# A change to a kernel

A Trainium2 kernel in raw Bass. Each change is traced through the code before it is run; then its result is given, and at the end why.

## The inputs

From the reference program:

~~~python
D_MODEL = 2048
BATCH = 1
SEQ = 256
DEPTH = 2
CHUNK = 64
N_MIXERS = 2
N_ATTN_LAYERS = (DEPTH + 1) // 2
N_CONV_LAYERS = DEPTH // 2
HEAD_DIM = 64
N_Q_HEADS = D_MODEL // HEAD_DIM
N_KV_HEADS = 8
GROUPS = N_Q_HEADS // N_KV_HEADS
WINDOW = 128
WINDOW_CHUNKS = WINDOW // CHUNK
ROPE_THETA = 500000.0
ROT_DIM = HEAD_DIM // 4
ROT_HALF = ROT_DIM // 2
CONV_WIDTH = 31
D_FF = 5632
FFN_CONV_WIDTH = 3
LN_EPS = 1e-5
ALPHA = (2.0 * DEPTH) ** 0.25
BETA = (8.0 * DEPTH) ** -0.25
kernel_name = "hybrid_swa_sink_conformer_convffn_deepnorm"
_drawn_inputs = setup_inputs
def setup_inputs(seed: int = 0) -> dict:
    key = jax.random.key(seed)
    ks = jax.random.split(key, 20)
    f32 = jnp.float32
    d, hd = D_MODEL, N_Q_HEADS * HEAD_DIM
    kvd = N_KV_HEADS * HEAD_DIM
    def nrm(k, shape, scale):
        return jax.random.normal(k, shape, f32) * scale
    return {
        "x": jax.random.normal(ks[0], (BATCH, SEQ, d), f32),
        "attn_wq": nrm(ks[1], (N_ATTN_LAYERS, d, hd), d ** -0.5),
        "attn_wk": nrm(ks[2], (N_ATTN_LAYERS, d, kvd), d ** -0.5),
        "attn_wv": nrm(ks[3], (N_ATTN_LAYERS, d, kvd), d ** -0.5 * BETA),
        "attn_wo": nrm(ks[4], (N_ATTN_LAYERS, hd, d), hd ** -0.5 * BETA),
        "attn_sinks": nrm(ks[5], (N_ATTN_LAYERS, N_Q_HEADS), 0.5),
        "conv_w_in": nrm(ks[6], (N_CONV_LAYERS, d, 2 * d), d ** -0.5),
        "conv_dw": nrm(ks[7], (N_CONV_LAYERS, CONV_WIDTH, d), CONV_WIDTH ** -0.5),
        "conv_norm_g": 1.0 + nrm(ks[8], (N_CONV_LAYERS, d), 0.02),
        "conv_norm_b": nrm(ks[9], (N_CONV_LAYERS, d), 0.02),
        "conv_w_out": nrm(ks[10], (N_CONV_LAYERS, d, d), d ** -0.5 * BETA),
        "ffn_w_up": nrm(ks[11], (DEPTH, d, 2 * D_FF), d ** -0.5),
        "ffn_dw": nrm(ks[12], (DEPTH, FFN_CONV_WIDTH, 2 * D_FF), FFN_CONV_WIDTH ** -0.5),
        "ffn_w_down": nrm(ks[13], (DEPTH, D_FF, d), D_FF ** -0.5 * BETA),
        "norm_g": 1.0 + nrm(ks[14], (DEPTH, 2, d), 0.02),
        "norm_b": nrm(ks[15], (DEPTH, 2, d), 0.02),
    }
def setup_inputs(seed=0):
    import zlib
    import numpy as np
    out = dict(_drawn_inputs(seed))
    spreads = {}
    factors = {'attn_sinks': 199.414,
     'conv_norm_g': 69.848,
     'conv_norm_b': 67.961,
     'attn_wq': 3.494,
     'attn_wk': 3.481,
     'attn_wv': 2.712,
     'attn_wo': 2.69}
    for name, (base, spread) in spreads.items():
        noise = np.random.default_rng([zlib.crc32(name.encode()), seed]).standard_normal(out[name].shape)
        drawn = base * np.exp(spread * noise) if base else spread * noise
        out[name] = __import__('jax').numpy.asarray(drawn.astype(out[name].dtype))
    for name, factor in factors.items():
        out[name] = (out[name] * factor).astype(out[name].dtype)
    return out
~~~

## The kernel

This version passes the check below. Parts that the changes do not touch are left out, as marked.

~~~python
from contextlib import ExitStack
import numpy as np
import concourse.bass as bass
from concourse import mybir
ACT = mybir.ActivationFunctionType
ALU = mybir.AluOpType
AX = mybir.AxisListType
F32 = mybir.dt.float32
F32R = mybir.dt.float32r
P = 128
T = 256
TT = T // P
D = 2048
KD = D // P
F = 5632
KF = F // P
HD = 64
NH = D // HD
NKV = 8
GR = NH // NKV
# ... lines 21 to 24 left out
CW = 31
FW = 3
DEPTH = 2
# ... lines 28 to 30 left out
BANK = 512
RING = 4
CE = 1024
HALF = D // 2
MASKED = -1e38
TURN = {}
# ... lines 37 to 40 left out
    TURN[_name] = _t
# ... lines 42 to 45 left out
def trunk(nc, x_in, wq, wk, wv, wo, sinks, w_in, conv_dw, conv_g, conv_b, w_out, w_up, ffn_dw, w_down,
          norm_g, norm_b, rope, out):
    with ExitStack() as ctx:
        sem_count = [0]
        def sem(name):
            sem_count[0] += 1
            return ctx.enter_context(nc.semaphore(name))
# ... lines 53 to 56 left out
        def at(name, shape, dt, offset):
# ... lines 58 to 67 left out
        xT = put("xT", [P, KD, 2 * T], F32R)
        HT_AT = place[0]
        hT = put("hT", [P, KF, 2 * T], F32R)
        raw = put("raw", [P, RING, CE], F32)
        w_hi = put("w_hi", [P, RING, CE], F32R)
        w_lo = put("w_lo", [P, RING, CE], F32R)
        ident = put("ident", [P, P], F32)
        norm_cols = put("norm_cols", [P, 2 * 2 * DEPTH, KD], F32)
# ... lines 76 to 86 left out
        turned = put("turned", [P, 2, 2, T], F32)
# ... lines 88 to 114 left out
        ps = ctx.enter_context(nc.psum_tensor("ps", [P, 8, BANK], F32))
        raw_landed = [sem(f"raw_landed{s}") for s in range(RING)]
        hi_ready, lo_ready, chunks_done = sem("hi_ready"), sem("lo_ready"), sem("chunks_done")
# ... lines 118 to 125 left out
        w_view = {
            "wk": wk[0].rearrange("(k p) c -> p k c", p=P), "wv": wv[0].rearrange("(k p) c -> p k c", p=P),
            "wq": wq[0].rearrange("(k p) c -> p k c", p=P), "wo": wo[0].rearrange("(k p) c -> p k c", p=P),
            "w_out": w_out[0].rearrange("(k p) c -> p k c", p=P),
            "w_in": w_in[0].rearrange("(k p) (s c) -> p k s c", p=P, s=2),
# ... lines 131 to 134 left out
        def load(sp, turn, slot, sources):
            if not (isinstance(turn, int) and turn == 0):
                sp.wait_ge(lo_ready, turn * RING + (slot + 1 - RING))
            for i, source in enumerate(sources):
                to = raw[:, slot, i * (CE // 2):(i + 1) * (CE // 2)]
                if len(source.shape) == 3:
                    to = to.rearrange("p (a c) -> p a c", a=2)
                sp.dma_start(to, source).then_inc(raw_landed[slot], 16)
        def round_hi(a, turn, slot):
            a.wait_ge(raw_landed[slot], turn * 32 + 32)
            if not (isinstance(turn, int) and turn == 0):
                a.wait_ge(chunks_done, turn * RING + (slot + 1 - RING))
# ... lines 147 to 153 stand in the diff
            for s in slots:
                (round_hi if eng is SPLIT["act"] else take_lo)(eng, turn, s)
        def split_turns(eng, first, n):
            if n == 1:
                splits(eng, first)
            elif n > 1:
                with eng.Fori(0, n) as r:
                    splits(eng, r + first)
        def rows_chunk(pe, turn, slot, src, parts, first, last, bank_free=None, bank_done=None):
            pe.wait_ge(lo_ready, turn * RING + (slot + 1))
            for n, (bank, tok, products) in enumerate(parts):
                if first and bank_free is not None:
                    bank_free(n)
                for j, (k, col) in enumerate(products):
                    hi = src[:, k, tok * P:(tok + 1) * P]
                    lo = src[:, k, T + tok * P:T + (tok + 1) * P]
                    wh = w_hi[:, slot, col:col + BANK]
                    wl = w_lo[:, slot, col:col + BANK]
                    nc.tensor.matmul(ps[:, bank, :], hi, wh, start=(first and j == 0), stop=False)
                    nc.tensor.matmul(ps[:, bank, :], hi, wl, start=False, stop=False)
                    mm = nc.tensor.matmul(ps[:, bank, :], lo, wh, start=False,
                                          stop=(last and j == len(products) - 1))
# ... lines 176 to 212 stand in the diff
                    v = w_view[name]
                    load(sp, g * 2 + (TURN[name] + j // RING), j % RING,
                         [v[:, 2 * j:2 * j + 2, s, bass.ds(g * 256, 256)] for s in range(2)])
        def half_loads(sp, name, kt):
            with sp.Fori(0, 2) as h:
                for k in range(kt):
                    v = w_view[name]
                    load(sp, h * (kt // RING) + (TURN[name] + k // RING), k % RING,
                         [v[:, k, bass.ds(h * HALF + n * BANK, BANK)] for n in range(2)])
        def half_loads_k(sp, name, kt):
            with sp.Fori(0, 2) as h:
                with sp.Fori(0, kt // RING) as r:
                    for s in range(RING):
                        v = w_down[int(name[-1])]
                        rowsv = v[bass.ds(r * (RING * P) + s * P, P), bass.ds(h * HALF, HALF)]
                        load(sp, h * (kt // RING) + r + TURN[name], s,
                             [rowsv[:, n * BANK:(n + 1) * BANK] for n in range(2)])
        class Norm:
            def __init__(self, n):
                self.n = n
                self.bank_done = sem(f"bank_done{n}")
                self.summed = sem(f"summed{n}")
                self.stats = sem(f"stats{n}")
                self.small = sem(f"small{n}")
# ... lines 237 to 243 stand in the diff
        res = sem("residual")
        class Group:
            def __init__(self, n):
                self.free = sem(f"acc_free{n}")
# ... lines 248 to 251 left out
                self.hi = sem(f"hT_hi{n}")
                self.lo = sem(f"hT_lo{n}")
        ffn = [Group("_up0"), Group("_up1")]
# ... lines 255 to 286 stand in the diff
                    tap = ffn_taps[:, l, FW - 1 - j, bass.ds(g * 2 + (side * KF + m), 1)]
                    if j == 0:
                        v.wait_ge(s.free, g * 2 + (side + 1 + 4))
                        if n == 0:
                            v.wait_ge(s.act, g + 1)
                            v.wait_ge(s.gated, g + 1)
                        nc.vector.tensor_scalar(conv[:, side, m], up[:, side, m], tap, None, ALU.mult
                                                ).then_inc(s.taps, 1)
                    else:
                        v.wait_ge(s.taps, g * NT + (4 * j - 2 + n))
# ... lines 297 to 312 stand in the diff
            for side in range(2):
                a.wait_ge(s.free, g * 2 + (side + 1 + 2))
                nc.scalar.activation(cross[:, side], ps[:, 4 * b + 2 * side:4 * b + 2 * side + 2, T:2 * T],
                                     ACT.Copy).then_inc(s.cross, 1)
            a.wait_ge(s.free, g * 2 + 6)
            a.wait_ge(glu_done, g + 1)
            nc.scalar.activation(act[:], up[:, 1], ACT.Sigmoid).then_inc(s.act, 1)
        def cin_glu(v, g, b):
            s = cin
# ... lines 322 to 325 left out
            v.wait_ge(s.free, g * 2 + 6)
            v.wait_ge(s.taps, g * (2 * CW) + 1)
            nc.vector.tensor_tensor(glu[:, :, CW - 1:], up[:, 0], act[:], ALU.mult).then_inc(glu_done, 1)
        def cin_tap(v, g, j):
            s = cin
            for m in range(2):
# ... lines 332 to 334 left out
                if j == 0:
                    v.wait_ge(glu_done, g + 2)
                    nc.vector.tensor_scalar(o, i, tap, None, ALU.mult).then_inc(s.taps, 1)
# ... lines 338 to 341 left out
        def bank_complete(v, s, name, kt, h, b):
            if b < 3:
                v.wait_ge(s.bank_done, 3 * h + b + 1)
            else:
                v.wait_ge(chunks_done, TURN[name] * RING + kt * (h + 1))
        def add_residual(v, n, name, kt, h):
            s = norms[n]
            for b in range(4):
# ... lines 350 to 352 left out
                nc.vector.scalar_tensor_tensor(out=cols, in0=cols, scalar=ALPHA, in1=ps[:, b, :],
                                               op0=ALU.mult, op1=ALU.add).then_inc(s.summed, 1)
# ... lines 355 to 357 left out
        def stat(v, s, h, b):
            tok, c = b // 2, h * 2 + b % 2
            v.wait_ge(s.summed, 4 * h + b + 2)
            nc.vector.bn_stats(stats[:, tok, c, :], x[:, tok, c * BANK:(c + 1) * BANK]).then_inc(s.stats, 1)
        def deviation(v, small, std_sem, stats_sem, n_stats, step=0):
# ... lines 363 to 366 left out
            nc.vector.tensor_scalar(var_eps[:], mv[:, :, 1], EPS, None, ALU.add).then_inc(small, 1)
# ... lines 368 to 370 left out
            nc.vector.tensor_tensor(newton[:, 0], rstd[:, 1], rstd[:, 1], ALU.mult).then_inc(small, 1)
            v.wait_ge(small, 5)
            nc.vector.tensor_tensor(newton[:, 1], newton[:, 0], var_eps[:], ALU.mult).then_inc(small, 1)
            v.wait_ge(small, 6)
            nc.vector.tensor_scalar(newton[:, 2], newton[:, 1], -0.5, 1.5, ALU.mult, ALU.add).then_inc(small, 1)
            v.wait_ge(small, 7)
            nc.vector.tensor_tensor(rstd[:, 0], rstd[:, 1], newton[:, 2], ALU.mult).then_inc(small, 1)
# ... lines 378 to 381 left out
        def centre(v, n):
            s = norms[n]
            for c in range(4):
                for tok in range(TT):
                    cols = x[:, tok, c * BANK:(c + 1) * BANK]
                    nc.vector.tensor_scalar(cols, cols, mv[:, tok, 0:1], rstd[:, 0, tok:tok + 1],
# ... lines 388 to 398 stand in the diff
                    k = 2 * j + kk
# ... lines 400 to 433 stand in the diff
            for tok in range(TT):
                cols = x[:, tok, c * BANK:(c + 1) * BANK]
                nc.vector.tensor_tensor(cols, cols, rows[:, 0, c * BANK:(c + 1) * BANK], ALU.mult
                                        ).then_inc(res, 1)
            for tok in range(TT):
                cols = x[:, tok, c * BANK:(c + 1) * BANK]
# ... lines 440 to 463 stand in the diff
        exp_done, den_step, norm_done = sem("exp_done"), sem("den_step"), sem("norm_done")
        pT_turned, pT_ready, o_done, o_hi, o_lo = (sem("pT_turned"), sem("pT_ready"), sem("o_done"), sem("o_hi"),
                                                   sem("o_lo"))
# ... lines 467 to 469 left out
        def psum_scores(u):
            t = UNITS[u][1]
            b = 2 * (u % 2)
            v = ps[:, b:b + 1 + t, :]
            return v.rearrange("p b (g k) -> p (b g) k", k=width(t))
        def rotate(v, view, tok, i):
            h = view.shape[1]
            c = rope_sb[:, tok, 0:ROT].unsqueeze(1).broadcast_to([P, h, ROT])
            s = rope_sb[:, tok, ROT:2 * ROT].unsqueeze(1).broadcast_to([P, h, ROT])
# ... lines 479 to 481 left out
            nc.vector.tensor_tensor(rot[:, 0, 0:h], view[:, :, 0:ROT], c, ALU.mult).then_inc(rot_step, 1)
            nc.vector.tensor_tensor(rot[:, 1, 0:h, 0:RH], view[:, :, RH:ROT], s[:, :, 0:RH], ALU.mult
# ... lines 484 to 495 left out
        c_bcast, c_scaled, c_norm, c_silu, s_hi, s_lo = (sem("c_bcast"), sem("c_scaled"), sem("c_norm"),
                                                         sem("c_silu"), sem("s_hi"), sem("s_lo"))
# ... lines 498 to 524 left out
        def _(pool):
# ... lines 526 to 541 left out
            for n, name in ((0, "down0"), (1, "w_out"), (2, "down1")):
                pool.wait_ge(chunks_done, TURN[name] * RING)
# ... lines 544 to 549 stand in the diff
        @block.scalar
        def _(a):
            SPLIT["act"] = a
            for s in (ffn[0].act, ffn[0].hi, ffn[1].act, ffn[1].hi, cin.act):
                a.sem_inc(s, 1)
            for j in range(KD // 2):
                a.wait_ge(x_turned, j + 1)
                nc.scalar.activation(xT[:, 2 * j:2 * j + 2, 0:T],
                                     ps[:, j % 4, :].rearrange("p (k t) -> p k t", k=2), ACT.Copy
# ... lines 559 to 561 left out
            for t in range(1, TURN["wq"] + 1):
                if t == TURN["wq"]:
                    splits(a, t, range(RING - 1))
                    for tok in range(TT):
                        if tok == 0:
                            a.wait_ge(kv_bank_done, 2)
                        else:
                            a.wait_ge(chunks_done, TURN["wq"] * RING)
                        nc.scalar.activation(v_tok[:, tok], ps[:, 2 + tok, :], ACT.Copy).then_inc(v_copied, 1)
                    splits(a, t, [RING - 1])
                else:
                    splits(a, t)
                    if t == TURN["wv"]:
                        for tok in range(TT):
                            if tok == 0:
                                a.wait_ge(kv_bank_done, 1)
# ... lines 578 to 584 stand in the diff
                        a.wait_ge(q_bank_done, 3 * h + b + 1)
                    else:
                        a.wait_ge(chunks_done, TURN["wq"] * RING + KD * (h + 1))
# ... lines 588 to 593 stand in the diff
                if i < 2:
                    to = kT[:, :, i * P:(i + 1) * P]
# ... lines 596 to 599 left out
                nc.scalar.activation(to, ps[:, 4 + i % 4, :].rearrange("p (g t) -> p g t", g=4), ACT.Copy
                                     ).then_inc(qk_ready, 1)
            def exps(u):
# ... lines 603 to 606 left out
                for g in range(GR):
                    nc.scalar.activation(probs[:, u % 2, g, 0:width(t)], scores[:, u % 2, g, 0:width(t)],
                                         ACT.Exp, bias=smalls[:, u % 2, 2, g:g + 1],
# ... lines 610 to 612 left out
            for u, (n, t) in enumerate(UNITS):
# ... lines 614 to 619 left out
                nc.scalar.activation(probsT[:, u % 2, 0:b, :],
                                     ps[:, 4:5 + t, :].rearrange("p b (g q) -> p (b g) q", q=P), ACT.Copy
                                     ).then_inc(pT_ready, 1)
                a.wait_ge(o_done, u + 1)
                nc.scalar.activation(hT[:, 2 * n:2 * n + 2, t * P:(t + 1) * P],
# ... lines 625 to 648 stand in the diff
                    g = pair * 2 + b
                    splits(a, g * 2 + (t0 + 1))
                    splits(a, g * 2 + (t0 + 2), range(RING - 1))
                    cin_act(a, g, b, t0)
                    splits(a, g * 2 + (t0 + 2), [RING - 1])
            root(a, c_small, c_std)
            for j in range(KD // 2):
                a.wait_ge(c_norm, j + 1)
                for kk in range(2):
                    k = 2 * j + kk
                    if j >= 1:
                        a.wait_ge(s_lo, j)
                    nc.scalar.activation(silu_out[:, kk], conv_out[:, k], ACT.Silu, bias=conv_cols[:, 1, k:k + 1],
                                         scale=conv_cols[:, 0, k:k + 1]).then_inc(c_silu, 1)
                a.wait_ge(c_silu, 2 * j + 2)
# ... lines 664 to 673 stand in the diff
                      glu_done, norms[0].summed, norms[1].summed, norms[2].summed, norms[3].summed):
                v.sem_inc(s, 1)
            nc.vector.memset(mask[:], MASKED).then_inc(mask_made, 1)
            v.wait_ge(mask_made, 1)
            for part, lo, hi in ((0, 0, CHUNK), (64, 0, P), (0, P + CHUNK, P + 3 * CHUNK), (64, 2 * P, 2 * P + P)):
                nc.vector.memset(mask[part:part + CHUNK, lo:hi], 0.0).then_inc(mask_made, 1)
            for j in range(KD // 2):
                v.wait_ge(x_hi, j + 1)
                nc.vector.tensor_tensor(xT[:, 2 * j:2 * j + 2, T:2 * T],
                                        ps[:, j % 4, :].rearrange("p (k t) -> p k t", k=2),
                                        xT[:, 2 * j:2 * j + 2, 0:T].bitcast(F32), ALU.subtract).then_inc(x_lo, 1)
                if j < RING:
                    take_lo(v, 0, j)
            v.wait_ge(vectors_turned, 4)
            nc.vector.tensor_copy(norm_cols[:].rearrange("p a t -> p (a t)"), ps[:, 4, 0:P]).then_inc(vectors_ready, 1)
            nc.vector.tensor_copy(conv_cols[:].rearrange("p a t -> p (a t)"), ps[:, 4, P:P + 2 * KD]
                                  ).then_inc(vectors_ready, 1)
            for l in range(DEPTH):
                nc.vector.tensor_copy(ffn_taps[:, l].rearrange("p j t -> p (j t)"), ps[:, 5 + l, 0:FW * 2 * KF]
                                      ).then_inc(vectors_ready, 1)
            nc.vector.tensor_copy(conv_taps[:].rearrange("p t j -> p (t j)"), ps[:, 7, 0:KD * CW]
                                  ).then_inc(vectors_ready, 1)
            split_turns_from = 1
            for t in range(1, TURN["wq"] + 1):
                splits(v, t, range(RING - 1))
                if t == TURN["wv"] + 1:
                    v.wait_ge(rope_landed, 16)
# ... lines 701 to 710 stand in the diff
                w = width(t)
                sm = smalls[:, u % 2]
# ... lines 713 to 716 left out
                m = mask[:, t * P:t * P + w].unsqueeze(1).broadcast_to([P, GR, w])
                nc.vector.scalar_tensor_tensor(out=scores[:, u % 2, :, 0:w], in0=psum_scores(u), scalar=SCALE,
                                               in1=m, op0=ALU.mult, op1=ALU.add).then_inc(sc_masked, 1)
# ... lines 720 to 728 left out
                nc.vector.tensor_scalar(sm[:, 2], sm[:, 1], -1.0, None, ALU.mult).then_inc(neg_max, 1)
            def normalise(u):
# ... lines 731 to 733 left out
                nc.vector.tensor_tensor(sm[:, 6], sm[:, 4], sm[:, 5], ALU.add).then_inc(den_step, 1)
# ... lines 735 to 739 left out
                for g in range(GR):
                    p = probs[:, u % 2, g, 0:width(t)]
                    nc.vector.tensor_scalar(p, p, sm[:, 7, g:g + 1], None, ALU.mult).then_inc(norm_done, 1)
# ... lines 743 to 745 left out
            for u, (n, t) in enumerate(UNITS):
# ... lines 747 to 749 left out
                v.wait_ge(o_hi, u + 1)
                nc.vector.tensor_tensor(hT[:, 2 * n:2 * n + 2, T + t * P:T + (t + 1) * P],
# ... lines 752 to 797 stand in the diff
                nc.vector.bn_stats(stats[:, tok, c, :], ps[:, i, :]).then_inc(c_stats, 1)
            deviation(v, c_small, c_std, c_stats, 8)
            nc.vector.tensor_tensor(newton[:, 0], mv[:, :, 0], rstd[:, 0], ALU.mult).then_inc(c_small, 1)
            v.wait_ge(c_small, 9)
            nc.vector.tensor_scalar(shift[:], newton[:, 0], -1.0, None, ALU.mult).then_inc(c_shift, 1)
# ... lines 803 to 812 stand in the diff
                if j + 1 < KD // 2:
                    c_step(j + 1)
# ... lines 815 to 825 stand in the diff
        @block.tensor
        def _(pe):
# ... lines 828 to 835 left out
            nc.tensor.transpose(ps[:, 4, 0:P], norm_rows[:], ident[:])
            nc.tensor.transpose(ps[:, 4, P:P + 2 * KD], convn_rows[:], ident[0:2 * KD, 0:2 * KD]
                                ).then_inc(vectors_turned, 1)
            for l in range(DEPTH):
                for j in range(FW):
                    mm = nc.tensor.transpose(ps[:, 5 + l, j * 2 * KF:(j + 1) * 2 * KF], tap_rows[:, l, j, :],
                                             ident[0:2 * KF, 0:2 * KF])
                mm.then_inc(vectors_turned, 1)
            for t in range(KD):
                mm = nc.tensor.transpose(ps[:, 7, t * CW:(t + 1) * CW], dw_rows[:, t * P:(t + 1) * P],
                                         ident[0:CW, 0:CW])
            mm.then_inc(vectors_turned, 1)
# ... lines 848 to 855 left out
            with pe.Fori(0, 2) as h:
                for k in range(KD):
                    turn = h * (KD // RING) + (TURN["wq"] + k // RING)
# ... lines 859 to 862 left out
            for i in range(10):
# ... lines 864 to 866 left out
                for j in range(4):
                    if i < 2:
                        src = k_tok[:, i, j * P:(j + 1) * P]
                    else:
                        h, b = (i - 2) // 4, (i - 2) % 4
                        tok, kv = b // 2, 2 * h + b % 2
                        src = q_tok[:, tok, kv, j].rearrange("p e d -> p (e d)")
                    mm = nc.tensor.transpose(ps[:, 4 + i % 4, j * P:(j + 1) * P], src, ident[:])
                mm.then_inc(qk_turned, 1)
            pe.wait_ge(qk_ready, 10)
            def score(u):
# ... lines 878 to 883 left out
                for g in range(GR):
                    mm = nc.tensor.matmul(o[:, g, :], qT[64 * e:64 * e + 64, i * GR + g, t * P:(t + 1) * P],
                                          kT[64 * e:64 * e + 64, i, 0:w], start=True, stop=True)
                mm.then_inc(sc_done, 1)
            score(0)
            score(1)
            for u, (n, t) in enumerate(UNITS):
# ... lines 891 to 893 left out
                pt = ps[:, 4:5 + t, :].rearrange("p b (g q) -> p (b g) q", q=P)
                for g in range(GR):
                    for kb in range(t + 1):
                        mm = nc.tensor.transpose(pt[:, g * (t + 1) + kb, :], probs[:, u % 2, g, kb * P:(kb + 1) * P],
                                                 ident[:])
                mm.then_inc(pT_turned, 1)
# ... lines 900 to 904 left out
                for g in range(GR):
                    r = 64 * (g % 2)
                    o = ps[r:r + 64, 6 + u % 2, (g // 2) * P:(g // 2 + 1) * P]
                    for kb in range(t + 1):
                        mm = nc.tensor.matmul(o, v_tok[:, kb, n * HD:(n + 1) * HD],
                                              probsT[:, u % 2, g * (t + 1) + kb, :], start=(kb == 0), stop=(kb == t))
# ... lines 911 to 924 stand in the diff
                    pe.wait_ge(cin.taps, (2 * c + 2) * 2 * CW + 1)
                if i == 0:
                    pe.wait_ge(cin.free, 4 + KD)
                for j in range(4):
                    mm = nc.tensor.transpose(ps[:, i, j * P:(j + 1) * P],
                                             conv_out[:, 4 * c + j, tok * P:(tok + 1) * P], ident[:])
                mm.then_inc(c_turned, 1)
# ... lines 932 to 948 stand in the diff
        "conv_norm_b", "conv_w_out", "ffn_w_up", "ffn_dw", "ffn_w_down", "norm_g", "norm_b"]
def rope_table():
# ... lines 951 to 973 left out
~~~

## The check

Each version is built for the chip and then run in the instruction-level simulator with its race detector on. The run must end, and the outputs must be finite and agree with the reference within bounds. A version can fail by a data race, a semaphore race, a deadlock, NaN or inf, wrong values, a read of memory that it has not written, or a refusal by the build. The simulator fills memory that was never written with NaN and refuses most reads of bytes that still belong to an earlier tile. The race detector takes semaphore waits and drains, with what follows from them, as order. Queue order serves between TensorE's matmuls and transposes, except in the row-tile case below; on another engine it does not order a compute instruction's write after an earlier compute instruction's read, whatever the distance. It also counts as data races, when nothing orders them, two engines on one PSUM bank and 32-partition quadrant, reads included; two matmuls from different row tiles of one tiling mode into one bank and quadrant; and two Pool instructions in which different Q7 cores both read or both write the same 16 partitions, the cores being counted from each operand's start partition. A wait on an engine's compute instruction covers its earlier compute instructions. Most reads of SBUF or PSUM bytes last written under another tensor's name are refused, padding included.

## Change 1, to the kernel above

~~~diff
--- before.py
+++ after.py
@@ -147,7 +147,7 @@
             nc.scalar.activation(w_hi[:, slot, :], raw[:, slot, :], ACT.Copy).then_inc(hi_ready, 1)
         def take_lo(v, turn, slot):
             v.wait_ge(hi_ready, turn * RING + (slot + 1))
-            nc.vector.tensor_tensor(w_lo[:, slot, :], raw[:, slot, :], w_hi[:, slot, :].bitcast(F32),
+            v.tensor_tensor(w_lo[:, slot, :], raw[:, slot, :], w_hi[:, slot, :].bitcast(F32),
                                     ALU.subtract).then_inc(lo_ready, 1)
         SPLIT = {}
         def splits(eng, turn, slots=range(RING)):
@@ -176,37 +176,45 @@
                 if last and n < len(parts) - 1:
                     mm.then_inc(bank_done, 1)
             mm.then_inc(chunks_done, 1)
-        def halves(pe, name, src, kt, free, done):
+        def halves(pe, name, src, kt, free, done, src_ready=None):
             with pe.Fori(0, 2) as h:
                 for k in range(kt):
                     turn = h * (kt // RING) + (TURN[name] + k // RING)
                     parts = [(tok * 2 + n, tok, [(k, n * BANK)]) for tok in range(TT) for n in range(2)]
+                    if src_ready is not None and k % 2 == 0:
+                        pe.wait_ge(src_ready[0], k // 2 + 1 + src_ready[1])
                     rows_chunk(pe, turn, k % RING, src, parts, k == 0, k == kt - 1,
                                lambda b: pe.wait_ge(free, h * (b + 1) + 1), done)
-        def groups(pe, name, n_groups, free):
-            with pe.Fori(0, n_groups // 2) as pair:
+        def groups(pe, name, n_groups, free, before):
+            def group(pair, b, before=None):
+                for j in range(KD // 2):
+                    slot = j % RING
+                    turn = pair * 4 + (TURN[name] + 2 * b + j // RING)
+                    if j == 0:
+                        pe.wait_ge(free, pair * 4 + (2 * b + 2))
+                    if before is not None:
+                        before(j)
+                    pe.wait_ge(lo_ready, turn * RING + (slot + 1))
+                    for m in range(4):
+                        for kk in range(2):
+                            k = 2 * j + kk
+                            bank = 4 * b + m
+                            col = (m // 2) * 512 + kk * 256 + (m % 2) * P
+                            def low():
+                                nc.tensor.matmul(ps[:, bank, 0:T], w_lo[:, slot, col:col + P], xT[:, k, 0:T],
+                                                 start=False, stop=False, skip_group_check=True)
+                            if k > 0:
+                                low()
+                            mm = nc.tensor.matmul(ps[:, bank, :], w_hi[:, slot, col:col + P], xT[:, k, :],
+                                                  start=(k == 0), stop=(k == KD - 1), skip_group_check=True)
+                            if k == 0:
+                                low()
+                    mm.then_inc(chunks_done, 1)
+            group(0, 0, before)
+            group(0, 1)
+            with pe.Fori(1, n_groups // 2) as pair:
                 for b in range(2):
-                    for j in range(KD // 2):
-                        slot = j % RING
-                        turn = pair * 4 + (TURN[name] + 2 * b + j // RING)
-                        if j == 0:
-                            pe.wait_ge(free, pair * 4 + (2 * b + 2))
-                        pe.wait_ge(lo_ready, turn * RING + (slot + 1))
-                        for m in range(4):
-                            for kk in range(2):
-                                k = 2 * j + kk
-                                bank = 4 * b + m
-                                col = (m // 2) * 512 + kk * 256 + (m % 2) * P
-                                def low():
-                                    nc.tensor.matmul(ps[:, bank, 0:T], w_lo[:, slot, col:col + P], xT[:, k, 0:T],
-                                                     start=False, stop=False, skip_group_check=True)
-                                if k > 0:
-                                    low()
-                                mm = nc.tensor.matmul(ps[:, bank, :], w_hi[:, slot, col:col + P], xT[:, k, :],
-                                                      start=(k == 0), stop=(k == KD - 1), skip_group_check=True)
-                                if k == 0:
-                                    low()
-                        mm.then_inc(chunks_done, 1)
+                    group(pair, b)
         def group_loads(sp, name, n_groups):
             with sp.Fori(0, n_groups) as g:
                 for j in range(KD // 2):
@@ -237,7 +245,7 @@
                 self.std = sem(f"std{n}")
                 self.centred = sem(f"centred{n}")
                 self.turned = sem(f"turned{n}")
-                self.affine = sem(f"affine{n}")
+                self.affine_v, self.affine_a = sem(f"affine_v{n}"), sem(f"affine_a{n}")
                 self.hi = sem(f"xT_hi{n}")
                 self.lo = sem(f"xT_lo{n}")
         norms = [Norm(n) for n in range(4)]
@@ -255,32 +263,38 @@
         cin = Group("_in")
         glu_done, pads_made = sem("glu_done"), sem("pads_made")
         NT = 4 * FW
-        def ffn_act_1(a, l, g, b, turn0):
+        def ffn_act(a, l, g, b, t0):
             s = ffn[l]
-            a.wait_ge(chunks_done, (turn0 + g * 2 + 2) * RING)
+            turn = g * 2 + t0
+            a.wait_ge(chunks_done, (turn + 2) * RING)
             for side in range(2):
                 a.wait_ge(s.free, g * 2 + (side + 1 + 2))
                 nc.scalar.activation(cross[:, side], ps[:, 4 * b + 2 * side:4 * b + 2 * side + 2, T:2 * T],
                                      ACT.Copy).then_inc(s.cross, 1)
-        def ffn_act_2(a, l, g):
-            s = ffn[l]
+            splits(a, turn + 2, [3])
+            splits(a, turn + 3, [0])
             a.wait_ge(s.taps, (g + 1) * NT + 1)
             a.wait_ge(s.gated, g + 1)
             nc.scalar.activation(act[:], conv[:, 0], ACT.Silu).then_inc(s.act, 1)
+            splits(a, turn + 3, [1])
             a.wait_ge(s.gated, g + 2)
             nc.scalar.activation(hT[:, bass.ds(g * 2, 2), 0:T], up[:, 0], ACT.Copy).then_inc(s.hi, 1)
+            splits(a, turn + 3, [2, 3])
+            splits(a, turn + 4, [0, 1, 2])
         def add_cross(v, s, g, b):
             for side in range(2):
                 v.wait_ge(s.cross, g * 2 + (side + 1))
                 nc.vector.tensor_tensor(up[:, side], cross[:, side],
                                         ps[:, 4 * b + 2 * side:4 * b + 2 * side + 2, 0:T], ALU.add
                                         ).then_inc(s.free, 1)
-        def ffn_dve_1(v, l, g, b):
+        def ffn_dve(v, l, g, b, t0):
+            turn = g * 2 + t0
             s = ffn[l]
             v.wait_ge(s.hi, g + 1)
             v.wait_ge(s.lo, g + 1)
             v.wait_ge(s.taps, g * NT + 1)
             add_cross(v, s, g, b)
+            splits(v, turn + 2, [3])
             tiles = [(side, m) for side in range(2) for m in range(2)]
             for j in range(FW):
                 for n, (side, m) in enumerate(tiles):
@@ -297,16 +311,18 @@
                         nc.vector.scalar_tensor_tensor(
                             out=conv[:, side, m, j:T], in0=up[:, side, m, 0:T - j], scalar=tap,
                             in1=conv[:, side, m, j:T], op0=ALU.mult, op1=ALU.add).then_inc(s.taps, 1)
-        def ffn_dve_2(v, l, g):
-            s = ffn[l]
+            splits(v, turn + 3, [0])
             v.wait_ge(s.act, g + 2)
             v.wait_ge(s.taps, (g + 1) * NT + 1)
             nc.vector.tensor_tensor(up[:, 0], act[:], conv[:, 1], ALU.mult).then_inc(s.gated, 1)
+            splits(v, turn + 3, [1])
             v.wait_ge(s.gated, g + 2)
             v.wait_ge(s.hi, g + 2)
             h = hT[:, bass.ds(g * 2, 2), :]
             nc.vector.tensor_tensor(h[:, :, T:2 * T], up[:, 0], h[:, :, 0:T].bitcast(F32), ALU.subtract
                                     ).then_inc(s.lo, 1)
+            splits(v, turn + 3, [2, 3])
+            splits(v, turn + 4, [0, 1, 2])
         def cin_act(a, g, b, turn0):
             s = cin
             a.wait_ge(chunks_done, (turn0 + g * 2 + 2) * RING)
@@ -388,11 +404,16 @@
                                             ALU.subtract, ALU.mult).then_inc(s.centred, 1)
         def turn_pe(pe, n):
             s = norms[n]
-            for j in range(KD // 2):
+            def job(j):
                 pe.wait_ge(s.centred, 2 * (j // 2 + 1))
                 if j >= 4:
-                    pe.wait_ge(s.affine, 2 * (j - 3))
+                    pe.wait_ge((s.affine_v, s.affine_a)[j % 2], 2 * ((j - 4) // 2) + 2)
                 turn_job(pe, 4 + j % 4, j).then_inc(s.turned, 1)
+            def before(c):
+                for j in (range(4) if c == 0 else range(2 * c + 2, 2 * c + 4) if c < 3 else []):
+                    job(j)
+                pe.wait_ge(s.lo, c + 1)
+            return before
         def turn_job(pe, bank, j):
             for kk in range(2):
                 for tok in range(TT):
@@ -400,34 +421,44 @@
                     mm = nc.tensor.transpose(ps[:, bank, kk * T + tok * P:kk * T + (tok + 1) * P],
                                              x[:, tok, k * P:(k + 1) * P], ident[:])
             return mm
-        def turn_dve(v, n):
+        def affine(eng, n, j):
             s = norms[n]
-            def affine(j):
-                v.wait_ge(s.turned, j + 1)
-                if j >= 2:
-                    v.wait_ge(s.hi, j - 1)
-                    v.wait_ge(s.lo, j - 1)
-                for kk in range(2):
-                    k = 2 * j + kk
-                    nc.vector.tensor_scalar(turned[:, j % 2, kk], ps[:, 4 + j % 4, kk * T:(kk + 1) * T],
-                                            norm_cols[:, n, k:k + 1], norm_cols[:, 4 + n, k:k + 1],
-                                            ALU.mult, ALU.add).then_inc(s.affine, 1)
+            eng.wait_ge(s.turned, j + 1)
+            if j >= 2:
+                eng.wait_ge(s.hi, j - 1)
+                eng.wait_ge(s.lo, j - 1)
+            for kk in range(2):
+                k = 2 * j + kk
+                src = ps[:, 4 + j % 4, kk * T:(kk + 1) * T]
+                gain, bias = norm_cols[:, n, k:k + 1], norm_cols[:, 4 + n, k:k + 1]
+                if j % 2:
+                    mm = nc.scalar.activation(turned[:, 1, kk], src, ACT.Identity, bias=bias, scale=gain)
+                else:
+                    mm = nc.vector.tensor_scalar(turned[:, 0, kk], src, gain, bias, ALU.mult, ALU.add)
+                mm.then_inc((s.affine_v, s.affine_a)[j % 2], 1)
+        def turn_dve(v, n, split):
+            s = norms[n]
             def low(j):
                 v.wait_ge(s.hi, j + 1)
-                v.wait_ge(s.affine, 2 * j + 2)
                 hi = xT[:, 2 * j:2 * j + 2, 0:T].bitcast(F32)
                 nc.vector.tensor_tensor(xT[:, 2 * j:2 * j + 2, T:2 * T], turned[:, j % 2], hi,
                                         ALU.subtract).then_inc(s.lo, 1)
-            affine(0)
+            affine(v, n, 0)
             for j in range(KD // 2):
-                if j + 1 < KD // 2:
-                    affine(j + 1)
+                if j % 2 and j + 1 < KD // 2:
+                    affine(v, n, j + 1)
                 low(j)
-        def turn_act(a, n):
+                if j == 2:
+                    split()
+        def turn_act(a, n, split):
             s = norms[n]
             for j in range(KD // 2):
-                a.wait_ge(s.affine, 2 * j + 2)
+                if j % 2 == 0:
+                    affine(a, n, j + 1)
+                a.wait_ge((s.affine_v, s.affine_a)[j % 2], 2 * (j // 2) + 2)
                 nc.scalar.activation(xT[:, 2 * j:2 * j + 2, 0:T], turned[:, j % 2], ACT.Copy).then_inc(s.hi, 1)
+                if j == 1:
+                    split()
         def residual_piece(v, n, c):
             if c == 0:
                 v.wait_ge(rows_landed[n], 32)
@@ -440,24 +471,28 @@
                 v.wait_ge(res, n * 16 + 4 * c + tok + 1)
                 nc.vector.tensor_tensor(cols, cols, rows[:, 1, c * BANK:(c + 1) * BANK], ALU.add
                                         ).then_inc(res, 1)
-        def half_phase(eng, name, kt, after_half, update=None, ahead=True):
+        def half_phase(eng, name, kt, after_half, update=None, ahead=True, done=RING):
             n = kt // RING
             for h in range(2):
-                first = TURN[name] + h * n + 1
+                first = TURN[name] + h * n
                 more = ahead or h == 0
+                at = done if h == 0 else RING
+                turn = first + at // RING
+                if at % RING:
+                    splits(eng, turn, range(at % RING, RING))
+                    turn += 1
                 if update is not None and h == 0:
-                    splits(eng, first)
+                    if done == RING:
+                        splits(eng, turn)
+                        turn += 1
                     for s in range(RING):
                         update(s)
-                        splits(eng, first + 1, [s])
-                    split_turns(eng, first + 2, n - 3)
-                else:
-                    split_turns(eng, first, n - 1)
+                        splits(eng, turn, [s])
+                    turn += 1
+                split_turns(eng, turn, first + n - turn)
                 if more:
-                    splits(eng, first + n - 1, range(RING - 1))
-                after_half(h)
-                if more:
-                    splits(eng, first + n - 1, [RING - 1])
+                    splits(eng, first + n, range(RING - 1))
+                after_half(h, lambda: splits(eng, first + n, [RING - 1]) if more else None)
         k_tok_done, rotated, qk_turned, qk_ready = sem("k_tok_done"), sem("rotated"), sem("qk_turned"), sem("qk_ready")
         rot_step, copied, q_done = sem("rot_step"), sem("copied"), sem("q_done")
         sc_done, sc_masked, mx_step, neg_max = sem("sc_done"), sem("sc_masked"), sem("mx_step"), sem("neg_max")
@@ -544,6 +579,11 @@
                 for i, v in enumerate((norm_g, norm_b)):
                     pool.dma_start(rows[:, i, :], broadcast_rows(v[n // 2, n % 2:n % 2 + 1])
                                    ).then_inc(rows_landed[n], 16)
+                if n == 0:
+                    pool.wait_ge(lo_ready, (TURN["w_in"] + 1) * RING)
+                    with pool.Fori(0, TURN["w_out"] - TURN["w_in"]) as r:
+                        for slot in range(RING):
+                            take_lo(pool, r + TURN["w_in"] + 1, slot)
             pool.wait_ge(res, 3 * 16)
             for i, v in enumerate((norm_g, norm_b)):
                 pool.dma_start(rows[:, i, :], broadcast_rows(v[1, 1:2])).then_inc(rows_landed[3], 16)
@@ -578,7 +618,7 @@
                             else:
                                 a.wait_ge(chunks_done, TURN["wv"] * RING)
                             nc.scalar.activation(k_tok[:, tok], ps[:, tok, :], ACT.Copy).then_inc(copied, 1)
-            def q_out(h):
+            def q_out(h, split):
                 for b in range(4):
                     tok, i = b // 2, 2 * h + b % 2
                     if b < 3:
@@ -588,6 +628,7 @@
                     nc.scalar.activation(q_tok[:, tok, i].rearrange("p g e d -> p e g d"),
                                          ps[:, b, :].rearrange("p (e g d) -> p e g d", e=2, g=GR),
                                          ACT.Copy).then_inc(copied, 1)
+                split()
             half_phase(a, "wq", KD, q_out)
             for i in range(10):
                 a.wait_ge(qk_turned, i + 1)
@@ -625,24 +666,24 @@
                                      ps[:, 6 + u % 2, 0:2 * P].rearrange("p (j q) -> p j q", j=2), ACT.Copy
                                      ).then_inc(o_hi, 1)
             def norm_act(n):
-                def after(h):
+                def after(h, split):
                     if h == 1:
                         root(a, norms[n].small, norms[n].std)
-                        turn_act(a, n)
+                        turn_act(a, n, split)
+                    else:
+                        split()
                 return after
             half_phase(a, "wo", KD, norm_act(0))
             def ffn_phase(l):
                 t0 = TURN[f"up{l}"]
+                splits(a, t0 + 1)
+                splits(a, t0 + 2, range(RING - 1))
+                nc.scalar.preload_act_table(ACT.Silu)
                 with a.Fori(0, KF // 4) as pair:
                     for b in range(2):
-                        g = pair * 2 + b
-                        splits(a, g * 2 + (t0 + 1))
-                        splits(a, g * 2 + (t0 + 2), range(RING - 1))
-                        ffn_act_1(a, l, g, b, t0)
-                        splits(a, g * 2 + (t0 + 2), [RING - 1])
-                        ffn_act_2(a, l, g)
+                        ffn_act(a, l, pair * 2 + b, b, t0)
             ffn_phase(0)
-            half_phase(a, "down0", KF, norm_act(1))
+            half_phase(a, "down0", KF, norm_act(1), done=11)
             t0 = TURN["w_in"]
             with a.Fori(0, KD // 4) as pair:
                 for b in range(2):
@@ -664,10 +705,11 @@
                 nc.scalar.activation(hT[:, 2 * j:2 * j + 2, 0:T], silu_out[:], ACT.Copy).then_inc(s_hi, 1)
             half_phase(a, "w_out", KD, norm_act(2))
             ffn_phase(1)
-            def last(h):
+            def last(h, split):
                 if h == 1:
                     root(a, norms[3].small, norms[3].std)
-            half_phase(a, "down1", KF, last, ahead=False)
+                split()
+            half_phase(a, "down1", KF, last, ahead=False, done=11)
         @block.vector
         def _(v):
             for s in (ffn[0].taps, ffn[0].gated, ffn[0].lo, ffn[1].taps, ffn[1].gated, ffn[1].lo, cin.taps,
@@ -701,10 +743,12 @@
                     for tok in range(TT):
                         rotate(v, k_tok[:, tok].rearrange("p (h d) -> p h d", d=HD), tok, tok)
                 splits(v, t, [RING - 1])
-            def q_rot(h):
+            def q_rot(h, split):
                 for b in range(4):
                     tok, i = b // 2, 2 * h + b % 2
                     rotate(v, q_view(tok, i), tok, 2 + 4 * h + b)
+                    if b == 1:
+                        split()
             half_phase(v, "wq", KD, q_rot)
             def masked(u):
                 n, t = UNITS[u]
@@ -752,46 +796,44 @@
                                         ps[:, 6 + u % 2, 0:2 * P].rearrange("p (j q) -> p j q", j=2),
                                         hT[:, 2 * n:2 * n + 2, t * P:(t + 1) * P].bitcast(F32), ALU.subtract
                                         ).then_inc(o_lo, 1)
-            def norm_dve(n, name, kt):
-                def after(h):
+            def norm_dve(n, name, kt, free=None):
+                def after(h, split):
                     add_residual(v, n, name, kt, h)
+                    if h == 0 or n == 3:
+                        split()
                     if h == 1:
                         s = norms[n]
+                        if free is not None:
+                            v.wait_ge(s.summed, 9)
+                            v.sem_inc(free, 2)
                         deviation(v, s.small, s.std, s.stats, 8)
                         centre(v, n)
                         if n < 3:
-                            turn_dve(v, n)
+                            turn_dve(v, n, split)
+                            v.wait_ge(s.affine_a, KD // 2)
+                            v.wait_ge(s.affine_v, KD // 2)
+                            v.sem_inc(free, 2)
                 return after
-            def banks_free(s, centred, lo):
-                v.sem_inc(s.free, 4)
-            half_phase(v, "wo", KD, norm_dve(0, "wo", KD))
-            banks_free(ffn[0], None, None)
+            half_phase(v, "wo", KD, norm_dve(0, "wo", KD, ffn[0].free))
             def ffn_phase(l):
                 t0 = TURN[f"up{l}"]
+                splits(v, t0 + 1)
+                splits(v, t0 + 2, range(RING - 1))
                 with v.Fori(0, KF // 4) as pair:
                     for b in range(2):
-                        g = pair * 2 + b
-                        splits(v, g * 2 + (t0 + 1))
-                        splits(v, g * 2 + (t0 + 2), range(RING - 1))
-                        ffn_dve_1(v, l, g, b)
-                        splits(v, g * 2 + (t0 + 2), [RING - 1])
-                        ffn_dve_2(v, l, g)
+                        ffn_dve(v, l, pair * 2 + b, b, t0)
             ffn_phase(0)
-            half_phase(v, "down0", KF, norm_dve(1, "down0", KF), update=lambda c: residual_piece(v, 0, c))
-            banks_free(cin, None, None)
+            half_phase(v, "down0", KF, norm_dve(1, "down0", KF, cin.free),
+                       update=lambda c: residual_piece(v, 0, c), done=11)
             nc.vector.memset(glu[:, :, 0:CW - 1], 0.0).then_inc(pads_made, 1)
             v.wait_ge(pads_made, 1)
             t0 = TURN["w_in"]
             with v.Fori(0, KD // 4) as pair:
                 for b in range(2):
                     g = pair * 2 + b
-                    splits(v, g * 2 + (t0 + 1))
-                    splits(v, g * 2 + (t0 + 2), range(RING - 1))
                     cin_glu(v, g, b)
                     for j in range(CW):
                         cin_tap(v, g, j)
-                        if j == 6:
-                            splits(v, g * 2 + (t0 + 2), [RING - 1])
             for i in range(8):
                 tok, c = i // 4, i % 4
                 v.wait_ge(c_turned, i + 1)
@@ -803,10 +845,10 @@
             v.wait_ge(c_bcast, 1)
             def c_step(j):
                 o = conv_out[:, 2 * j:2 * j + 2]
-                nc.vector.tensor_tensor(o, o, ps[:, 0, 0:T].unsqueeze(1).broadcast_to([P, 2, T]), ALU.mult
+                nc.vector.tensor_tensor(o, o, ps[:, 4, 0:T].unsqueeze(1).broadcast_to([P, 2, T]), ALU.mult
                                         ).then_inc(c_scaled, 1)
                 v.wait_ge(c_scaled, j + 1)
-                nc.vector.tensor_tensor(o, o, ps[:, 0, T:2 * T].unsqueeze(1).broadcast_to([P, 2, T]), ALU.add
+                nc.vector.tensor_tensor(o, o, ps[:, 4, T:2 * T].unsqueeze(1).broadcast_to([P, 2, T]), ALU.add
                                         ).then_inc(c_norm, 1)
             c_step(0)
             for j in range(KD // 2):
@@ -815,11 +857,12 @@
                 v.wait_ge(s_hi, j + 1)
                 nc.vector.tensor_tensor(hT[:, 2 * j:2 * j + 2, T:2 * T], silu_out[:],
                                         hT[:, 2 * j:2 * j + 2, 0:T].bitcast(F32), ALU.subtract).then_inc(s_lo, 1)
-            half_phase(v, "w_out", KD, norm_dve(2, "w_out", KD), update=lambda c: residual_piece(v, 1, c))
-            banks_free(ffn[1], None, None)
+            v.wait_ge(lo_ready, (TURN["w_out"] + 1) * RING)
+            half_phase(v, "w_out", KD, norm_dve(2, "w_out", KD, ffn[1].free),
+                       update=lambda c: residual_piece(v, 1, c))
             ffn_phase(1)
             half_phase(v, "down1", KF, norm_dve(3, "down1", KF), update=lambda c: residual_piece(v, 2, c),
-                       ahead=False)
+                       ahead=False, done=11)
             v.wait_ge(norms[3].centred, 8)
             for c in range(4):
                 residual_piece(v, 3, c)
@@ -911,14 +954,10 @@
                 mm.then_inc(o_done, 1)
             pe.wait_ge(o_lo, len(UNITS))
             halves(pe, "wo", hT, KD, norms[0].summed, norms[0].bank_done)
-            turn_pe(pe, 0)
-            pe.wait_ge(norms[0].lo, KD // 2)
-            groups(pe, "up0", KF // 2, ffn[0].free)
-            pe.wait_ge(ffn[0].lo, KF // 2 + 1)
-            halves(pe, "down0", hT, KF, norms[1].summed, norms[1].bank_done)
-            turn_pe(pe, 1)
-            pe.wait_ge(norms[1].lo, KD // 2)
-            groups(pe, "w_in", KD // 2, cin.free)
+            groups(pe, "up0", KF // 2, ffn[0].free, turn_pe(pe, 0))
+            pe.wait_ge(ffn[0].free, 4 + KF - 2)
+            halves(pe, "down0", hT, KF, norms[1].summed, norms[1].bank_done, (ffn[0].lo, 1))
+            groups(pe, "w_in", KD // 2, cin.free, turn_pe(pe, 1))
             for i in range(8):
                 tok, c = i // 4, i % 4
                 if i < 4:
@@ -932,17 +971,14 @@
             pe.wait_ge(c_shift, 1)
             for i, col in enumerate((rstd[:, 0], shift[:])):
                 for tok in range(TT):
-                    mm = nc.tensor.matmul(ps[:, 0, i * T + tok * P:i * T + (tok + 1) * P],
+                    mm = nc.tensor.matmul(ps[:, 4, i * T + tok * P:i * T + (tok + 1) * P],
                                           col[:, tok:tok + 1].broadcast_to([P, P]), ident[:], start=True, stop=True)
             mm.then_inc(c_bcast, 1)
+            halves(pe, "w_out", hT, KD, norms[2].summed, norms[2].bank_done, (s_lo, 0))
             pe.wait_ge(c_norm, KD // 2)
-            pe.wait_ge(s_lo, KD // 2)
-            halves(pe, "w_out", hT, KD, norms[2].summed, norms[2].bank_done)
-            turn_pe(pe, 2)
-            pe.wait_ge(norms[2].lo, KD // 2)
-            groups(pe, "up1", KF // 2, ffn[1].free)
-            pe.wait_ge(ffn[1].lo, KF // 2 + 1)
-            halves(pe, "down1", hT, KF, norms[3].summed, norms[3].bank_done)
+            groups(pe, "up1", KF // 2, ffn[1].free, turn_pe(pe, 2))
+            pe.wait_ge(ffn[1].free, 4 + KF - 2)
+            halves(pe, "down1", hT, KF, norms[3].summed, norms[3].bank_done, (ffn[1].lo, 1))
 def ARENA_START(nc, arena):
     return 16512
 _INS = ["x", "attn_wq", "attn_wk", "attn_wv", "attn_wo", "attn_sinks", "conv_w_in", "conv_dw", "conv_norm_g",
~~~

### Trace

1. Hunks in order.
- `take_lo` issues on `v` instead of `nc.vector`.
- `halves` gains `src_ready`. `groups` peels pair 0 and gains a `before` hook.
- `affine` becomes `affine_v` and `affine_a`.
- The ffn act and dve parts are merged, with splits placed among them and reaching turn+4.
- `turn_pe` becomes jobs run inside group 0. `turn_dve` and `turn_act` share the affine and take `split`.
- `half_phase` gains `done` and a split callback.
- Pool takes `w_lo` for w_in+1 up to w_out.
- `free` is raised 2+2 instead of 4.
- The conv broadcast moves from bank 0 to bank 4.
- PE waits before the down and w_out phases change.

2. Handover of `lo_ready`: can increments from DVE and Pool mix? In down0 h=1, DVE takes turn `first + n` = w_in, slots 0..2, and slot 3 through `split()` after `low(2)`. That makes (w_in+1)*4, exactly the value Pool waits for. Pool's Fori covers r = 0..(w_out-w_in-1). w_in has 8 groups of 2 turns, so 16 turns: w_in+1 first, w_out last, ending at (w_out+1)*4. DVE waits for `(TURN["w_out"] + 1) * RING` before `half_phase`, whose first turn is first+1. The writers are disjoint and each handover is behind a wait.

3. Pool's accesses. It reads `raw` and `w_hi`, both in SBUF, and writes `w_lo` in SBUF, never PSUM. All three start at partition 0 over 128 partitions, so each Q7 core keeps its own 16, as the Trainium skill's GPSIMD page describes. WAR on `w_lo`: ACT's `round_hi` waits for `chunks_done` of the old turn before raising `hi_ready`, and Pool waits for `hi_ready`. Reloading `raw` waits for `lo_ready`. Both close. The subtract is an ordinary fp32 elementwise op. Nothing printed forbids the F32R output on Pool; the Trainium skill does not say.

4. Can Pool's program order block? The `n == 0` block comes after the rows for norm 0 are issued. Rows 1 wait for `chunks_done >= w_out*4`, which the w_in groups reach with turns up to w_out-1. DVE needs rows 1 only in `residual_piece(v, 1, 0)`, after its wait for Pool's last turn. There is no cycle.

5. Norm transposition inside group 0 of up0. PE first needs `free >= 2`. DVE gives it after `summed` 9 (1+4+4), so banks 0..3 have been read. `before(0)` runs jobs 0..3 in banks 4..7, then waits for `lo` 1. DVE: affine(0). ACT: affine(1), hi(0). DVE: low(0), affine(2). ACT: hi(1), then slot 3. DVE: low(1). ACT: affine(3) needs hi 2 and lo 2, both present, then hi(2). DVE: low(2), then slot 3, whose `hi_ready` ACT already gave. DVE affine(4) needs `turned` 5, which is job 4 in `before(1)`, after chunk 0; that chunk's slot 0 was split ahead. No cycle.

6. Bank reuse: job 4 waits for `affine_v >= 2` (j=0), job 5 for `affine_a >= 2` (j=1), job 6 for `affine_v >= 4` (j=2), job 7 for `affine_a >= 4` (j=3). Each is the previous reader of that bank. Jobs 6 and 7 come before chunk 2. Chunks 3..7 only wait for `lo` 4..8. Group 0 writes banks 0..3, DVE reads 4 and 6, ACT reads 5 and 7, so no pair shares a bank.

7. `turned`: is a half overwritten too early? affine(3) on ACT writes half 1 after lo 2, hence after low(1), and its own hi 2. affine(2) on DVE writes half 0 after hi 1 and lo 1. `low(j)` lost its affine wait: for even j, `hi` j+1 follows ACT's wait on `affine_v`; for odd j the writer is ACT itself, before hi. ACT reading `norm_cols` follows DVE's `centred` through PE's `turned`. Gain and bias are [P,1] pointers, legal for an activation.

8. Banks 4..7 for group 1: `free >= 4` arrives after `affine_v` 8 and `affine_a` 8. Four jobs of two instructions each give 8. ACT's cross copy for g=0 waits for 3 and 4; both are satisfied. Group 2 waits for 6, which is add_cross of group 0.

9. ffn splits. Before the loop: t0+1 whole, t0+2 slots 0..2. For g: turn+2 slot 3, turn+3 slots 0..3, turn+4 slots 0..2. Next g starts at turn+4 slot 3. Contiguous, and identical on both engines. turn+3 slot 0 needs chunk 0 of group g+1, whose `free` value is 2g+4 = add_cross of g-1, already done. DVE's turn+3 slot 0 waits for ACT, which issues it before its Silu wait. Slot 1: ACT issues it after Silu, while DVE forms `gated` first and then takes it. Middle trips repeat this.

10. Last trip, g=21: turn = t0+42, so splits reach t0+46 slot 2. down0 starts at t0+44: 4+4+3 = 11, matching `done=11`. ACT's t0+45 slot 0 needs down0 chunk k=0, which needs `free >= 46` (4 + 21*2, group 20 read) and `ffn.lo >= 2`. t0+46 slots 0..2 need k=4..6, hence lo at most 5. Only k=42 needs group 21's lo, 23. No deadlock. Down0 writes banks 0..3 while group 21 drains 4..7.

11. `half_phase` down0, n=11, h=0: slot 3 of first+2, update with first+3, then first+4..first+10 (7 turns), then ahead first+11. ACT without update: first+3..first+10, 8 turns. The next half starts at +1. For w_out, n=4: first+1, first+2, then first+3. Each path calls `split` once; q_rot does at b==1, waiting for ACT's q_out, which does not need DVE's later rotations by the printed lines. The `copied` users partly left out are unchanged.

12. Conv broadcast. Bank 4's bn_stats ended before `c_shift`, so PE may write it. w_out halves then write banks 0..3, also past their bn_stats, while `c_step` reads bank 4. k=0,1 wait for s_lo 1, the last pair for 8; initial s_lo is 0, matching offset 0. Turn w_out is already taken by Pool, so chunks need DVE splits only from k=4, after the c loop. Bank 4 is next written by the up1 jobs, behind `c_norm` 8.

13. Residual into `x` against PE's transposes: DVE waits for hi 8, and ACT waited for `turned` 8, so x reads are over. xT pieces are written for k that PE has not yet reached, each behind `lo`.

14. Weighing: no fault is met. The riskiest new access is Pool's write of `w_lo` with a shared `lo_ready`; `pool.wait_ge(lo_ready, (TURN["w_in"] + 1) * RING)` and DVE's matching wait close it. What is left is the F32R output on Pool and left-out lines such as the arena offsets. The forecast is a pass.

Verdict before the run: it passes the check (chance of passing: 84 in 100).

### Result

The version passed the check.

## Why change 1 passed

A near version failed with a data race:

~~~text
PsumBankConflict: PSUM bank conflict (core 0): Activation READ(ps) and the earlier DVE READ(ps) both use PSUM bank 4, partitions 0-31, and nothing orders them: the earlier instruction is DVE instruction #366 and engine Activation is only synchronized with DVE instructions through #359.
[cut]
~~~

From that version to this one (the hunks that bear on the fault; one other is left out):

~~~diff
--- before.py
+++ after.py
@@ -425,19 +424,17 @@
         def affine(eng, n, j):
             s = norms[n]
-            is_act = eng is SPLIT["act"]
             eng.wait_ge(s.turned, j + 1)
             if j >= 2:
                 eng.wait_ge(s.hi, j - 1)
                 eng.wait_ge(s.lo, j - 1)
-            kk = 1 if is_act else 0
-            k = 2 * j + kk
-            src = ps[:, 4 + j % 4, kk * T:(kk + 1) * T]
-            gain, bias = norm_cols[:, n, k:k + 1], norm_cols[:, 4 + n, k:k + 1]
-            if is_act:
-                nc.scalar.activation(turned[:, j % 2, kk], src, ACT.Identity, bias=bias, scale=gain
-                                     ).then_inc(s.affine_a, 1)
-            else:
-                nc.vector.tensor_scalar(turned[:, j % 2, kk], src, gain, bias, ALU.mult, ALU.add
-                                        ).then_inc(s.affine_v, 1)
+            for kk in range(2):
+                k = 2 * j + kk
+                src = ps[:, 4 + j % 4, kk * T:(kk + 1) * T]
+                gain, bias = norm_cols[:, n, k:k + 1], norm_cols[:, 4 + n, k:k + 1]
+                if j % 2:
+                    mm = nc.scalar.activation(turned[:, 1, kk], src, ACT.Identity, bias=bias, scale=gain)
+                else:
+                    mm = nc.vector.tensor_scalar(turned[:, 0, kk], src, gain, bias, ALU.mult, ALU.add)
+                mm.then_inc((s.affine_v, s.affine_a)[j % 2], 1)
         def turn_dve(v, n, split):
             s = norms[n]
@@ -449,5 +446,5 @@
             affine(v, n, 0)
             for j in range(KD // 2):
-                if j + 1 < KD // 2:
+                if j % 2 and j + 1 < KD // 2:
                     affine(v, n, j + 1)
                 low(j)
@@ -456,10 +453,8 @@
         def turn_act(a, n, split):
             s = norms[n]
-            affine(a, n, 0)
             for j in range(KD // 2):
-                if j + 1 < KD // 2:
+                if j % 2 == 0:
                     affine(a, n, j + 1)
-                a.wait_ge(s.affine_v, j + 1)
-                a.wait_ge(s.affine_a, j + 1)
+                a.wait_ge((s.affine_v, s.affine_a)[j % 2], 2 * (j // 2) + 2)
                 nc.scalar.activation(xT[:, 2 * j:2 * j + 2, 0:T], turned[:, j % 2], ACT.Copy).then_inc(s.hi, 1)
                 if j == 1:
~~~

The easiest place to break was the shared normalisation after the transposes. `turn_job` puts two column blocks into one bank, `ps[:, 4 + j % 4, ...]`, and both ACT and DVE now drain such banks.

The passing code divides the work by job: `if j % 2:` sends both `kk` blocks of an odd job to ACT, and the even jobs go to DVE. `turn_dve` calls `affine` only for even j, and `turn_act` only for odd j. DVE therefore reads banks 4 and 6, ACT banks 5 and 7.

The near version divided by column: `kk = 1 if is_act else 0`, with both engines calling `affine` for every j. For j = 0 both waited only for `turned` 1, then read different columns of bank 4. The message reports exactly two reads, Activation and DVE, on bank 4, with DVE instruction #366 unordered against a synchronisation that reaches only #359. The pair is likely affine(0), since the message does not name the job; j = 4 uses bank 4 too.

The rule is in the check and the message, and the Trainium skill's PSUM page agrees: two engines on one bank and quadrant collide, reads against reads and disjoint columns included. On trn2 the page measured a hardware error and wrong data for such reads. Neither version has a chip run shown: not run.

The trace in hindsight. The forecast was right. Step 6 decided it, with "DVE reads 4 and 6, ACT reads 5 and 7"; step 7 closed the reuse of `turned`.

The last step ranked Pool's `w_lo` write as the riskiest access, while the near run failed at the bank split that step 6 had closed. The pass settles, for build and simulator only, the doubt about an F32R output on Pool and the doubt about the arena offsets. Steps 4 and 11 rested partly on left-out lines around Pool's row loads and the `copied` users.

To carry over. When a change shares the draining of PSUM between ACT and DVE, list the banks each engine reads and what orders them: splitting one bank by columns still collides when nothing orders the two engines, while whole banks per engine do not.
